# A change to a kernel

A Trainium2 kernel in Tile. Each change is traced through the code before it is run; then its result is given, and at the end why.

## The inputs

From the reference program:

~~~python
D_MODEL = 2048
BATCH = 1
SEQ = 256
DEPTH = 1
DEC_BATCH = 8
DEC_SEQ = 8
PAST_LEN = 256
PAGE_SIZE = 128
N_MEM = 256
FOX_HEADS = 8
FOX_HEAD_DIM = 128
FOX_WIDTH = FOX_HEADS * FOX_HEAD_DIM
Q_BLOCK = 128
SSD_HEADS = 16
SSD_HEAD_DIM = 64
SSD_WIDTH = SSD_HEADS * SSD_HEAD_DIM
SSD_GROUPS = 2
SSD_HEADS_PER_GROUP = SSD_HEADS // SSD_GROUPS
SSD_STATE = 128
SSD_CHUNK = 128
CONV_WIDTH = 4
CONV_DIM = SSD_WIDTH + 2 * SSD_GROUPS * SSD_STATE
MIX_WIDTH = FOX_WIDTH + SSD_WIDTH
XATTN_HEADS = 4
XATTN_HEAD_DIM = 128
XATTN_WIDTH = XATTN_HEADS * XATTN_HEAD_DIM
D_FF = 5632
FFN_RESIDUAL = 0.5
EPS = 1e-6
IN_SPLITS = (FOX_WIDTH, 2 * FOX_WIDTH, 3 * FOX_WIDTH, 3 * FOX_WIDTH + FOX_HEADS,
             3 * FOX_WIDTH + FOX_HEADS + SSD_WIDTH,
             3 * FOX_WIDTH + FOX_HEADS + SSD_WIDTH + CONV_DIM)
IN_PROJ_WIDTH = IN_SPLITS[-1] + SSD_HEADS
kernel_name = "fox_ssd_parallel_heads_macaron_decode_step"
~~~

The reference program's inputs, by name, type and shape:

~~~text
x_prompt: float32 [1, 256, 2048]
x_sample: float32 [8, 8, 2048]
cache_fox_k: float32 [1, 20, 128, 8, 128]
cache_fox_v: float32 [1, 20, 128, 8, 128]
cache_fox_logf: float32 [1, 20, 128, 8]
cache_mem_k: float32 [1, 8, 256, 4, 128]
cache_mem_v: float32 [1, 8, 256, 4, 128]
state_ssm: float32 [1, 8, 16, 64, 128]
state_conv: float32 [1, 8, 3, 1536]
page_table: int32 [8, 2]
mem_prompt: float32 [1, 256, 2048]
ffn1_norm: float32 [1, 2048]
ffn1_w_gate: float32 [1, 2048, 5632]
ffn1_w_up: float32 [1, 2048, 5632]
ffn1_w_down: float32 [1, 5632, 2048]
mix_norm: float32 [1, 2048]
w_in: float32 [1, 2048, 5656]
fox_b_f: float32 [1, 8]
fox_q_norm: float32 [1, 128]
fox_k_norm: float32 [1, 128]
conv_w: float32 [1, 4, 1536]
conv_b: float32 [1, 1536]
ssd_dt_bias: float32 [1, 16]
ssd_A_log: float32 [1, 16]
ssd_D: float32 [1, 16]
ssd_out_norm: float32 [1, 1024]
w_out: float32 [1, 2048, 2048]
xattn_norm: float32 [1, 2048]
mem_norm: float32 [1, 2048]
xattn_w_q: float32 [1, 2048, 512]
xattn_w_kv: float32 [1, 2048, 1024]
xattn_q_norm: float32 [1, 128]
xattn_k_norm: float32 [1, 128]
xattn_w_o: float32 [1, 512, 2048]
ffn2_norm: float32 [1, 2048]
ffn2_w_gate: float32 [1, 2048, 5632]
ffn2_w_up: float32 [1, 2048, 5632]
ffn2_w_down: float32 [1, 5632, 2048]
~~~

## The kernel

This version passes the check below. Parts that the changes do not touch are left out, as marked.

~~~python
from contextlib import ExitStack
import numpy as np
import concourse.bass as bass
from concourse import mybir
F32 = mybir.dt.float32
F32R = mybir.dt.float32r
I32 = mybir.dt.int32
AF = mybir.ActivationFunctionType
ALU = mybir.AluOpType
AX = mybir.AxisListType
PSUM = bass.MemoryType.PSUM
P = 128
D = 2048
KD = D // P
TP = 256
TS = 64
T = TP + TS
DFF = 5632
NF = DFF // P
FC = 4
NCH = NF // FC
H = 8
B = 8
XH = 4
NH = 16
NMEM = 256
EPS = 1e-6
NEG = -1e30
SCALE = 128.0 ** -0.5
V_G1, V_GM, V_GX, V_GE, V_G2 = 0, 16, 32, 48, 64
V_FQ, V_FK, V_XQ, V_XK = 80, 81, 82, 83
V_CW, V_CB, V_D, V_GO = 84, 132, 144, 152
V_BIAS, V_AL = 160, 161
NV = 162
# ... lines 35 to 38 left out
def constants():
# ... lines 40 to 76 left out
    c1[:, C_BM:C_BM + 8] = np.where(np.arange(8)[None, :] == (i % 64 // 8)[:, None], 1.0, 0.0)
    return c0, c1, c2
class Layer:
    def __init__(self, ctx, tc, I, O):
        self.tc, self.nc, self.I, self.O = tc, tc.nc, I, O
        self.ctx = ctx
        self.slot, self.due, self.queue, self.at, self.regs = 0, {}, [], 0, {}
    def pool(self, name, bufs=1, side=None):
        return self.tc.tile_pool(name=name, bufs=bufs, side=side, reuse_waits="tile")
    def step(self, g):
        w = next(g, 0)
        if w:
            self.due.setdefault(self.slot + w, []).append(g)
    def spawn(self, g, after=1):
        self.due.setdefault(self.slot + after, []).append(g)
    def tick(self):
        self.slot += 1
        for g in self.due.pop(self.slot, []):
            self.step(g)
        if self.queue and self.slot >= self.at:
            gap, g = self.queue.pop(0)
            self.at = self.slot + gap
            self.step(g)
    def drain(self):
        while self.due or self.queue:
            self.tick()
    def unit(self, dram):
        nc, g = self.nc, self.g
        w = g.tile([P, 1024], F32, tag="wr", name="wr", bufs=WR_BUFS)
        nc.sync.dma_start(out=w, in_=dram)
        h = g.tile([P, 1024], F32R, tag="wh", name="wh", bufs=WH_BUFS)
        nc.scalar.copy(out=h, in_=w)
        l = g.tile([P, 1024], F32R, tag="wl", name="wl", bufs=WH_BUFS)
        nc.vector.tensor_tensor(out=l, in0=w, in1=h.bitcast(F32), op=ALU.subtract)
        return h, l
    def mm3(self, out, wh, wl, xh, xl, first, last):
        mm = self.nc.tensor.matmul
        mm(out=out, lhsT=wh, rhs=xh, start=first, stop=False)
        mm(out=out, lhsT=wh, rhs=xl, start=False, stop=False)
        mm(out=out, lhsT=wl, rhs=xh, start=False, stop=last)
    def dense(self, units, xh, xl, ks, n=T):
        ps = self.ps.tile([P, 512], F32, tag="mm", name="mm", bufs=2)
        if not isinstance(xh, list):
            xh, xl = [xh[:, k, :] for k in ks], [xl[:, k, :] for k in ks]
        i = 0
        for dram in units:
            h, l = self.unit(dram)
            for u in range(8):
                k = ks[i]
                self.mm3(ps[:, :n], h[:, u * P:(u + 1) * P], l[:, u * P:(u + 1) * P], xh[k], xl[k],
                         i == 0, i == len(ks) - 1)
                i += 1
            self.tick()
        return ps
    def small(self, cols=512, name="sm"):
        return self.ps.tile([P, cols], F32, tag="sm", name=name, bufs=4)
    def long(self, name):
        return self.ps.tile([P, 512], F32, tag="acc", name=name, bufs=2)
    def split(self, h, l, x, gain=None):
        nc = self.nc
        if gain is None:
            nc.scalar.copy(out=h, in_=x)
            nc.vector.tensor_tensor(out=l, in0=x, in1=h.bitcast(F32), op=ALU.subtract)
        else:
            nc.scalar.activation(out=h, in_=x, func=AF.Identity, scale=gain)
            nc.vector.scalar_tensor_tensor(out=l, in0=x, scalar=gain, in1=h.bitcast(F32), op0=ALU.mult,
                                           op1=ALU.subtract)
    def square_into(self, acc, x, first, n=T):
        nc = self.nc
        if first:
            nc.scalar.activation(out=acc, in_=x, func=AF.Square)
        else:
            s = self.g.tile([P, T], F32, tag="sq", name="sq", bufs=2)
            nc.scalar.activation(out=s[:, :n], in_=x, func=AF.Square)
            nc.gpsimd.tensor_tensor(out=acc, in0=acc, in1=s[:, :n], op=ALU.add)
    def rstd(self, acc, count, tag="r", n=T, pool=None):
        r = (pool or self.g).tile([P, T], F32, tag=tag, name=tag, bufs=1)
        self.spawn(self.rstd_steps(r, acc, count, n))
        return r
    def rstd_steps(self, r, acc, count, n):
        nc = self.nc
        ps = self.small(name="ssq")
        nc.tensor.matmul(out=ps[:, :n], lhsT=self.ones, rhs=acc, start=True, stop=True)
        nc.scalar.activation(out=r[:, :n], in_=ps[:, :n], func=AF.Sqrt, bias=self.eps, scale=1.0 / count)
        nc.vector.reciprocal(out=r[:, :n], in_=r[:, :n])
        yield 0
    def new_x(self, pool=None):
        g = self.g
        self.xh = (pool or g).tile([P, KD, T], F32R, tag="xa", name="xh")
        self.xl = g.tile([P, KD, T], F32R, tag="xb", name="xl")
        self.acc = g.tile([P, T], F32, tag="acc", name="acc", bufs=2)
    def feed(self, m, x, gain):
        self.split(self.xh[:, m, :], self.xl[:, m, :], x, self.vec[:, gain + m:gain + m + 1])
        self.square_into(self.acc, x, m == 0)
    def ffn(self, x, wgu, wd, finish):
        nc = self.nc
        r = self.rstd(self.acc, D)
        xh, xl = self.xh, self.xl
        with self.pool("ffn", 2) as fp:
            def down(c, hh, hl):
                for mp in range(8):
                    h, l = self.unit(wd[c, mp])
                    for m2 in range(2):
                        m = 2 * mp + m2
                        ps = self.small()
                        for k in range(FC):
                            o = (m2 * FC + k) * P
                            self.mm3(ps[:, :T], h[:, o:o + P], l[:, o:o + P], hh[:, k, :], hl[:, k, :], k == 0,
                                     k == FC - 1)
                        nc.vector.scalar_tensor_tensor(out=x[:, m, :], in0=ps[:, :T], scalar=0.5, in1=x[:, m, :],
                                                       op0=ALU.mult, op1=ALU.add)
                        if c == NCH - 1:
                            finish(m)
            prev = None
            for c in range(NCH):
                hh = fp.tile([P, FC, T], F32R, tag="hh", name="hh")
                hl = fp.tile([P, FC, T], F32R, tag="hl", name="hl")
                for j in range(FC):
                    m = c * FC + j
                    pg = self.dense([wgu[0][m, 0], wgu[0][m, 1]], xh, xl, range(KD))
                    a = fp.tile([P, T], F32, tag="a", name="a")
                    nc.vector.tensor_tensor(out=a, in0=pg[:, :T], in1=r, op=ALU.mult)
                    nc.scalar.activation(out=a, in_=a, func=AF.Silu)
                    pu = self.dense([wgu[1][m, 0], wgu[1][m, 1]], xh, xl, range(KD))
                    u = fp.tile([P, T], F32, tag="u", name="u")
                    nc.vector.tensor_tensor(out=u, in0=pu[:, :T], in1=r, op=ALU.mult)
                    nc.vector.tensor_tensor(out=u, in0=u, in1=a, op=ALU.mult)
                    self.split(hh[:, j, :], hl[:, j, :], u)
                if prev is not None:
                    down(*prev)
                prev = (c, hh, hl)
            down(*prev)
    def gates_in(self, ps, r):
        u = self.h.tile([P, T], F32, tag="v", name="u", bufs=2)[:48]
        self.nc.vector.tensor_tensor(out=u, in0=ps[:48, :T], in1=r[:48], op=ALU.mult)
        return u
    def gates(self, u):
        nc, m = self.nc, self.h
        vec, sgn = self.vec, self.sgn
        R = 48
        tb = m.tile([P, 2], F32, tag="tb", name="tb")
        nc.vector.tensor_tensor(out=tb[:R, 0:1], in0=vec[:R, V_BIAS:V_BIAS + 1], in1=sgn[:R], op=ALU.mult)
        nc.scalar.activation(out=tb[32:48, 1:2], in_=vec[32:48, V_AL:V_AL + 1], func=AF.Exp)
        nc.vector.tensor_scalar(out=u, in0=u, scalar1=sgn[:R], scalar2=tb[:R, 0:1], op0=ALU.mult, op1=ALU.add)
        e = m.tile([P, T], F32, tag="qk", name="e", bufs=4)[:R]
        nc.vector.scalar_tensor_tensor(out=e, in0=u, scalar=-1.0, in1=u, op0=ALU.mult, op1=ALU.max)
        nc.scalar.activation(out=e, in_=e, func=AF.Exp, scale=-1.0)
        yield 2
        s = m.tile([P, T], F32, tag="qk", name="s", bufs=4)[:R]
# ... lines 226 to 229 left out
        s2 = m.tile([P, T], F32, tag="qk", name="s2", bufs=4)[:R]
# ... lines 231 to 243 left out
        lg = self.h.tile([P, T], F32, tag="qk", name="lg", bufs=4)
        nc.gpsimd.memset(lg[0:R], 0.0)
        nc.vector.tensor_scalar(out=lg[0:8], in0=u[0:8], scalar1=-1.0, scalar2=None, op0=ALU.mult)
        nc.sync.dma_start(out=self.O["logf"], in_=lg[0:8])
        for b in range(B):
            nc.sync.dma_start(out=self.lfp[8 * b:8 * b + 8, 256:264], in_=lg[0:8, TP + 8 * b:TP + 8 * b + 8])
        nc.vector.tensor_scalar(out=lg[32:48], in0=u[32:48], scalar1=tb[32:48, 1:2], scalar2=-1.0, op0=ALU.mult,
                                op1=ALU.mult)
        c2 = self.h.tile([P, T], F32, tag="v", name="c2", bufs=2)
# ... lines 253 to 259 left out
        for c in range(2):
            o = c * P
            nc.scalar.activation(out=st[96:112, o:o + P], in_=st[32:48, o:o + P], func=AF.Exp, scale=-1.0,
                                 bias=st[32:48, o + P - 1:o + P])
        av = st[32:48, TP:T].rearrange("p (b t) -> p b t", t=8)
        d = m.tile([P, B, 8], F32, tag="dts", name="dts")
        nc.vector.tensor_tensor(out=d[32:48], in0=av[:, :, 7:8].to_broadcast([16, B, 8]), in1=av, op=ALU.subtract)
        nc.scalar.activation(out=st[96:112, TP:T], in_=d[32:48].rearrange("p b t -> p (b t)"), func=AF.Exp)
        el = m.tile([P, 9], F32, tag="el", name="el")
        nc.scalar.activation(out=el[32:48, 0:1], in_=st[32:48, 255:256], func=AF.Exp)
        nc.scalar.activation(out=el[32:48, 1:9], in_=av[:, :, 7], func=AF.Exp)
        cd = m.tile([P, 9, 16], F32, tag="cdr", name="cdr")
        nc.vector.tensor_tensor(out=cd[32:48], in0=self.ident[32:48, 32:48].unsqueeze(1).to_broadcast([16, 9, 16]),
# ... lines 273 to 276 left out
        for k in range(3):
            n = P if k < 2 else TS
            nc.tensor.transpose(pt[:n, k * 112:(k + 1) * 112], st[0:112, k * P:k * P + n], self.ident[0:112, 0:112])
        nc.vector.tensor_copy(out=nt[:, 0:2, :], in_=pt[:, 0:224].rearrange("p (k c) -> p k c", k=2))
# ... lines 281 to 283 left out
        nc.vector.tensor_scalar(out=na[0:TS, 2, :], in0=nt[0:TS, 2, 32:48], scalar1=-1.0, scalar2=None, op0=ALU.mult)
        nc.scalar.activation(out=self.es[0:TS], in_=nt[0:TS, 2, 32:48], func=AF.Exp)
        pc = self.small(name="pcd")
        nc.tensor.matmul(out=pc[:, 0:144], lhsT=self.ones[32:48, :], rhs=cd[32:48].rearrange("p b h -> p (b h)"),
# ... lines 288 to 297 left out
        t = m.tile([P, 4, 8], F32, tag="ctt", name="ctt")
# ... lines 299 to 301 left out
    def conv(self, j, ps, r):
        nc, s, vec = self.nc, self.s, self.vec
        raw = s.tile([P, 347], F32, tag="raw", name="raw", bufs=2)
        pr = raw[:, 0:259]
        sm = raw[:, 259:347].rearrange("p (b t) -> p b t", t=11)
        nc.gpsimd.memset(raw[:, 0:3], 0.0)
        nc.gpsimd.tensor_copy(out=sm[:, :, 0:3], in_=self.spx[:, j, :, :])
        nc.vector.tensor_tensor(out=pr[:, 3:259], in0=ps[:, 0:TP], in1=r[:, 0:TP], op=ALU.mult)
        nc.vector.tensor_tensor(out=sm[:, :, 3:11], in0=ps[:, TP:T].rearrange("p (b t) -> p b t", t=8),
                                in1=r[:, TP:T].rearrange("p (b t) -> p b t", t=8), op=ALU.mult)
        nc.gpsimd.tensor_copy(out=self.cvo[:, j, 0, :], in_=pr[:, 256:259])
        nc.gpsimd.tensor_copy(out=self.cvo[:, j, 1:9, :], in_=sm[:, :, 8:11])
        a = s.tile([P, T], F32, tag="cva", name="cva", bufs=2)
        ap, as_ = a[:, 0:TP], a[:, TP:T].rearrange("p (b t) -> p b t", t=8)
        w = [vec[:, V_CW + 4 * j + i:V_CW + 4 * j + i + 1] for i in range(4)]
        cb = vec[:, V_CB + j:V_CB + j + 1]
        nc.vector.tensor_scalar(out=ap, in0=pr[:, 0:256], scalar1=w[0], scalar2=cb, op0=ALU.mult, op1=ALU.add)
        nc.vector.tensor_scalar(out=as_, in0=sm[:, :, 0:8], scalar1=w[0], scalar2=cb, op0=ALU.mult, op1=ALU.add)
        for i in range(1, 4):
            nc.vector.scalar_tensor_tensor(out=ap, in0=pr[:, i:i + 256], scalar=w[i], in1=ap, op0=ALU.mult,
                                           op1=ALU.add)
            nc.vector.scalar_tensor_tensor(out=as_, in0=sm[:, :, i:i + 8], scalar=w[i], in1=as_, op0=ALU.mult,
                                           op1=ALU.add)
        dst = self.xs[:, j, :] if j < 8 else self.bc[:, j - 8, :]
        nc.scalar.activation(out=dst, in_=a, func=AF.Silu)
    def blocks(self):
        return ((0, P), (P, P), (TP, TS))
    def bc_prep(self):
        nc, s = self.nc, self.s
        self.bn = s.tile([P, 2, 256], F32, tag="bn", name="bn")
        self.bs = s.tile([P, 256], F32, tag="bs", name="bs")
        for k, (o, n) in enumerate(self.blocks()):
            pt = self.small(name="ptb")
            for gr in range(2):
                nc.tensor.transpose(pt[:n, gr * P:(gr + 1) * P], self.bc[:, gr, o:o + n], self.ident)
            if k < 2:
                nc.scalar.copy(out=self.bn[:, k, :], in_=pt[:, 0:256])
            else:
                nc.scalar.copy(out=self.bs[0:TS], in_=pt[0:TS, 0:256])
                nc.scalar.copy(out=self.bs[TS:P], in_=pt[0:TS, 0:256])
        self.cb = s.tile([P, 2, T], F32, tag="cb", name="cb")
        self.cm, self.yo = [], []
        for gr in range(2):
            cm = s.tile([P, B, TS], F32, tag="cm", name="cm", bufs=2)
            nc.gpsimd.memset(cm, 0.0)
            self.cm.append(cm)
            dg = cm.rearrange("p b t -> p (b t)")
            dst = bass.AP(dg.tensor, dg.offset, [list(dg.ap[0]), [TS + 8, B], [1, 8]])
            nc.gpsimd.tensor_copy(out=dst, in_=self.bc[:, 2 + gr, TP:T].rearrange("p (b t) -> p b t", t=8))
        yield 1
        for gr in range(2):
# ... lines 353 to 358 left out
    def group(self, gr):
        nc, s = self.nc, self.s
        self.xdt = xdt = s.tile([P, 3, 512], F32, tag="xdt", name="xdt")
        for k, (o, n) in enumerate(self.blocks()):
            pt = self.small(name="ptx")
            for j in range(4):
# ... lines 365 to 370 left out
        for k, n in ((2, TS), (0, P), (1, P)):
            t = s.tile([P, 512], F32, tag="xde", name="xde", bufs=2)
            xe.append(t)
            nc.gpsimd.tensor_tensor(
                out=t[:n].rearrange("p (h q) -> p h q", q=64),
                in0=xdt[:n, k, :].rearrange("p (h q) -> p h q", q=64),
                in1=self.nt[:n, k, 96 + 8 * gr:104 + 8 * gr].unsqueeze(2).to_broadcast([n, 8, 64]), op=ALU.mult)
            if k == 2:
                self.xx = xx = s.tile([P, 512], F32R, tag="xx", name="xx")
                nc.scalar.copy(out=xx[0:TS], in_=t[0:TS])
                nc.vector.tensor_tensor(out=xx[TS:P], in0=t[0:TS], in1=xx[0:TS].bitcast(F32), op=ALU.subtract)
        yield 2
        sl = slice(gr * 512, (gr + 1) * 512)
        self.hs = hs = s.tile([P, 512], F32, tag="hs", name="hs")
        ps = self.small(name="pst")
        nc.tensor.matmul(out=ps, lhsT=self.bn[:, 0, gr * P:(gr + 1) * P], rhs=xe[1], start=True, stop=True)
        nc.scalar.copy(out=hs, in_=ps)
        h1 = s.tile([P, 512], F32, tag="xde", name="h1", bufs=2)
        nc.gpsimd.tensor_tensor(out=h1.rearrange("p (h q) -> p h q", q=64), in0=hs.rearrange("p (h q) -> p h q", q=64),
                                in1=self.cd[:, 0, 8 * gr:8 * gr + 8].unsqueeze(2).to_broadcast([P, 8, 64]),
                                op=ALU.mult)
        yield 1
        ps = self.small(name="pst")
        nc.tensor.matmul(out=ps, lhsT=self.bn[:, 1, gr * P:(gr + 1) * P], rhs=xe[2], start=True, stop=True)
        nc.vector.tensor_tensor(out=h1, in0=h1, in1=ps, op=ALU.add)
        nc.sync.dma_start(out=self.O["p_ssm"][:, sl], in_=h1)
    def sample_read(self, gr, b):
        nc, s = self.nc, self.s
        stt = s.tile([P, 512], F32, tag="ss", name="ss", bufs=5)
        nc.sync.dma_start(out=stt, in_=self.I["sst"][b, gr])
        yield 2
        if b == 0:
            self.pyo = self.long("pyo")
        nc.tensor.matmul(out=self.pyo[:TS], lhsT=self.cm[gr][:, b, :], rhs=stt, start=b == 0, stop=b == B - 1)
        gs = slice(gr * P, (gr + 1) * P)
        mask = self.c1[:, C_BM + b:C_BM + b + 1]
        bh = s.tile([P, P], F32R, tag="bh", name="bh", bufs=2)
        bl = s.tile([P, P], F32R, tag="bl", name="bl", bufs=2)
# ... lines 409 to 411 left out
        sv = stt.rearrange("p (h q) -> p h q", q=64)
        nc.gpsimd.tensor_tensor(
            out=sv, in0=sv, in1=self.cd[:, 1 + b, 8 * gr:8 * gr + 8].unsqueeze(2).to_broadcast([P, 8, 64]),
            op=ALU.mult)
        yield 1
        ps = self.small(name="pss")
# ... lines 418 to 421 left out
        if b == B - 1:
            yo = s.tile([P, 512], F32, tag="cm", name="yo", bufs=2)
# ... lines 424 to 428 left out
    def ssd_heads(self, j):
        nc, s = self.nc, self.s
        gr = j // 4
        e = s.tile([P, P], F32, tag="ebc", name="ebc", bufs=2)
        ws = []
        for hh in range(2):
# ... lines 435 to 438 left out
            w = s.tile([P, T], F32, tag="w", name="w", bufs=4)
# ... lines 440 to 455 left out
        py = self.small(name="py")
# ... lines 457 to 468 left out
    def gate(self, j, ps, r, between=None):
        nc = self.nc
        z = self.f.tile([P, T], F32, tag="z", name="z", bufs=2)
        nc.vector.tensor_tensor(out=z, in0=ps[:, :T], in1=r, op=ALU.mult)
        if between:
            between()
        nc.scalar.activation(out=z, in_=z, func=AF.Silu)
        y = self.xs[:, j, :]
        nc.vector.tensor_tensor(out=y, in0=y, in1=z, op=ALU.mult)
    def head_norms(self, vs, gains, outs, n=T):
        nc = self.nc
        pss = self.small(name="pss4")
        for i, v in enumerate(vs):
            s = self.g.tile([P, T], F32, tag="sq", name="sq", bufs=2)
# ... lines 483 to 486 left out
        rr = self.g.tile([P, T], F32, tag="sq", name="rr", bufs=2)
# ... lines 488 to 497 left out
    def softmax_rows(self, pool, x, n, tag):
        nc = self.nc
        mx = pool.tile([P, 4], F32, tag=tag + "mx", name=tag + "mx", bufs=2)
        for i, (src, dst) in enumerate(x):
            nc.vector.tensor_reduce(out=mx[:, i:i + 1], in_=src, axis=AX.X, op=ALU.max, negate=True)
        for i, (src, dst) in enumerate(x):
            nc.scalar.activation(out=dst, in_=src, func=AF.Exp, bias=mx[:, i:i + 1], accum_out=mx[:, 2 + i:3 + i])
        nc.vector.reciprocal(out=mx[:, 2:2 + len(x)], in_=mx[:, 2:2 + len(x)])
        for i, (src, dst) in enumerate(x):
            nc.vector.tensor_scalar(out=dst, in0=dst, scalar1=mx[:, 2 + i:3 + i], scalar2=None, op0=ALU.mult)
    def fox_heads(self, hs, qk, vv):
        gk = self.vec[:, V_FK:V_FK + 1]
        yield from self.head_norms(qk, (self.gq, gk, self.gq, gk), qk)
        yield 1
        for n, h in enumerate(hs):
            self.spawn(self.fox_prompt(h, qk[2 * n], qk[2 * n + 1], vv[n]), 1 + 2 * n)
    def fox_prompt(self, h, q, k, v):
# ... lines 515 to 521 left out
        vn = m.tile([P, TP], F32, tag="vn", name="vn", bufs=2)
# ... lines 523 to 530 left out
        l = m.tile([P, 384], F32, tag="l", name="l", bufs=2)
# ... lines 532 to 541 left out
        p = m.tile([P, 384], F32, tag="pt", name="pt", bufs=1)
# ... lines 543 to 548 left out
    def fox_past(self):
        nc, m = self.nc, self.m
        ix = m.tile([P, 2], I32, tag="ix", name="ix")
        pt = self.I["pt"]
        nc.gpsimd.dma_start(out=ix[0:64], in_=bass.AP(pt.tensor, pt.offset, [[2, 8], [0, 8], [1, 2]]))
        fx = m.tile([P, 2], F32, tag="fx", name="fx")
# ... lines 555 to 557 left out
        for j in range(2):
            iu = m.tile([P, 1], mybir.dt.uint32, tag="iu%d" % j, name="iu")
# ... lines 560 to 562 left out
    def page(self, b, j):
        if (b, j) not in self.regs:
            self.regs[b, j] = self.nc.sync.value_load(self.pgs[0:1, 2 * b + j:2 * b + j + 1], min_val=0,
                                                      max_val=self.npool - 1)
        return self.regs[b, j]
    def fox_unit(self, u):
# ... lines 569 to 573 left out
        def load_k(i):
            t = f.tile([P, 4, 264], F32, tag="kt", name="kt", bufs=4)
            for j in range(2):
                nc.sync.dma_start(
                    out=t[:, :, j * P:(j + 1) * P],
                    in_=self.I["ck"][bass.ds(self.page(b0 + i, j), 1), :, hf * 512:(hf + 1) * 512].rearrange(
                        "o d (h s) -> d (o h) s", h=4))
            o = 8 * (b0 + i)
            nc.gpsimd.tensor_copy(out=t[:, :, 256:264], in_=self.ks[:, hs, o:o + 8])
            kt.append(t)
        def load_v(i):
            t = f.tile([P, 2, 512], F32, tag="vt", name="vt", bufs=4)
            for j in range(2):
                nc.sync.dma_start(out=t[:, j, :], in_=self.I["cv"][bass.ds(self.page(b0 + i, j), 1), hf].rearrange(
                    "o s c -> s (o c)"))
            vp.append(t)
# ... lines 590 to 611 left out
        l = f.tile([P, 264], F32, tag="ls", name="ls", bufs=1)
# ... lines 613 to 615 left out
        pe = f.tile([P, 8, 8], F32, tag="pe", name="pe", bufs=1)
# ... lines 617 to 643 left out
        os_ = f.tile([P, P], F32, tag="os", name="os", bufs=1)
# ... lines 645 to 652 left out
    def mixer(self, x1):
        nc, I, O, vec = self.nc, self.I, self.O, self.vec
        xh, xl = self.xh, self.xl
        r = self.rstd(self.acc, D)
        with self.pool("m") as m:
            self.m = m
            self.c1 = m.tile([P, NC1], F32, tag="c1", name="c1")
            nc.scalar.dma_start(out=self.c1, in_=I["c1"])
            self.gq = m.tile([P, 1], F32, tag="gq", name="gq")
            nc.vector.tensor_scalar(out=self.gq, in0=vec[:, V_FQ:V_FQ + 1], scalar1=SCALE, scalar2=None, op0=ALU.mult)
            self.rowh = m.tile([P, 1], F32, tag="rowh", name="rowh")
            nc.scalar.dma_start(out=self.rowh[0:64], in_=I["rowh"])
            self.pgs = m.tile([1, 16], I32, tag="pgs", name="pgs")
            nc.scalar.dma_start(out=self.pgs, in_=I["pt"].rearrange("a b -> (a b)").unsqueeze(0))
            self.npool = I["ck"].shape[0]
            self.xs = m.tile([P, 8, T], F32, tag="xs", name="xs")
            self.fh = m.tile([P, H, T], F32R, tag="fh", name="fh")
            self.fl = m.tile([P, H, T], F32R, tag="fl", name="fl")
            self.qs = m.tile([P, H, TS], F32, tag="qs", name="qs")
            self.ks = m.tile([P, H, TS], F32, tag="ks", name="ks")
            self.vs = m.tile([P, H, P], F32, tag="vs", name="vs")
            self.acy = m.tile([P, T], F32, tag="acy", name="acy")
            self.st = m.tile([P, T], F32, tag="st", name="st")
            self.hl = m.tile([P, T], F32R, tag="hl", name="hl")
            self.nt = m.tile([P, 3, 112], F32, tag="nt", name="nt")
            self.na = m.tile([P, 3, 16], F32, tag="na", name="na")
            self.es = m.tile([P, 16], F32, tag="es", name="es")
            self.cd = m.tile([P, 9, 16], F32, tag="cdb", name="cdb")
            self.ct = m.tile([P, 4], F32, tag="ct", name="ct")
            self.lfp = m.tile([P, 264], F32, tag="lfp", name="lfp")
            self.cp = m.tile([P, 264], F32, tag="cp", name="cp")
# ... lines 684 to 686 left out
            def proj(i):
                return self.dense([I["win"][i, 0], I["win"][i, 1]], xh, xl, range(KD))
            def heads(pr):
                qk, vv = [], []
                for h in (2 * pr, 2 * pr + 1):
                    for n in range(3):
                        p = proj(13 + 3 * h + n)
                        t = hp.tile([P, T], F32, tag="qk" if n < 2 else "v", name="qkv", bufs=4 if n < 2 else 2)
                        nc.vector.tensor_tensor(out=t, in0=p[:, :T], in1=r, op=ALU.mult)
                        (qk if n < 2 else vv).append(t)
                    nc.sync.dma_start(out=O["fox_v"][h], in_=t)
                self.spawn(self.fox_heads((2 * pr, 2 * pr + 1), qk, vv))
            with self.pool("h") as hp:
                self.h = hp
                with self.pool("s") as s:
                    self.s = s
                    self.bc = s.tile([P, 4, T], F32, tag="bc", name="bc")
                    self.spx = s.tile([P, 12, B, 3], F32, tag="spx", name="spx")
                    nc.scalar.dma_start(out=self.spx, in_=I["scv"])
                    self.cvo = s.tile([P, 12, 9, 3], F32, tag="cvo", name="cvo")
# ... lines 707 to 724 left out
                with self.pool("f") as f:
                    self.f = f
                    self.qm = f.tile([P, 16, 32], F32, tag="qm", name="qm")
                    self.ptm = f.tile([P, 2, 16, 32], F32, tag="ptm", name="ptm")
                    self.pnm = f.tile([P, 4, P], F32, tag="pnm", name="pnm")
# ... lines 730 to 734 left out
                    s0 = f.tile([P, 2, 4, T], F32R, tag="s0", name="s0")
                    s1 = [None]
                    def split_y(j):
                        if j == 4:
                            s1[0] = self.g.tile([P, 2, 8, T], F32R, tag="xb", name="s1")
                        t = s0 if j < 4 else s1[0]
                        self.split(t[:, 0, j % 4, :], t[:, 1, j % 4, :], self.xs[:, j, :],
                                   vec[:, V_GO + j:V_GO + j + 1])
# ... lines 743 to 753 left out
                    yh = [(s0 if j < 4 else s1[0])[:, 0, j % 4, :] for j in range(8)]
                    yl = [(s0 if j < 4 else s1[0])[:, 1, j % 4, :] for j in range(8)]
                    ry = self.rstd(self.acy, 1024, tag="ry", pool=m)
                    self.x = x = self.g.tile([P, KD, T], F32, tag="xa", name="x2")
                    for k in range(0, KD, 4):
                        nc.scalar.dma_start(out=x[:, k:k + 4, :], in_=x1[k:k + 4].rearrange("k p t -> p k t"))
                    for mm in range(KD):
                        ps = self.dense([I["wo"][1, mm]], yh, yl, range(8))
                        t = f.tile([P, T], F32, tag="z", name="ot", bufs=2)
                        nc.vector.tensor_tensor(out=t, in0=ps[:, :T], in1=ry, op=ALU.mult)
                        nc.vector.tensor_tensor(out=x[:, mm, :], in0=x[:, mm, :], in1=t, op=ALU.add)
                    print("left", len(self.queue), len(self.due), self.slot)
                    self.drain()
            self.xr = self.tc.tile_pool(name="xr", bufs=1, side="right")
            self.xrp = self.xr.__enter__()
            self.mpc = self.tc.tile_pool(name="mem", bufs=1, side="right")
            self.mp = self.mpc.__enter__()
            self.new_x(self.xrp)
            for mm in range(KD):
                ps = self.dense([I["wo"][0, mm]], self.fh, self.fl, range(8))
                nc.vector.tensor_tensor(out=x[:, mm, :], in0=x[:, mm, :], in1=ps[:, :T], op=ALU.add)
                self.feed(mm, x[:, mm, :], V_GX)
                if mm % 4 == 0:
                    self.memory(mm // 4)
    def memory(self, q):
        nc, a = self.nc, self.mp
        if q == 0:
            self.mh = a.tile([P, KD, NMEM], F32R, tag="mh", name="mh")
            self.ml = a.tile([P, KD, NMEM], F32R, tag="ml", name="ml")
            self.macc = a.tile([P, NMEM], F32, tag="macc", name="macc")
        t = a.tile([P, 4, NMEM], F32, tag="mraw", name="mraw", bufs=1)
        nc.scalar.dma_start(out=t, in_=self.I["mem"][:, 4 * q:4 * q + 4, :])
        for i in range(4):
            k = 4 * q + i
            self.split(self.mh[:, k, :], self.ml[:, k, :], t[:, i, :], self.vec[:, V_GE + k:V_GE + k + 1])
            self.square_into(self.macc, t[:, i, :], k == 0, NMEM)
    def memory_rms(self, a):
        nc, acc = self.nc, self.macc
        self.mr = self.rstd(acc, D, tag="rm", n=NMEM, pool=a)
        self.mc = a.tile([P, 2], F32, tag="mc", name="mc")
        yield 1
        pm = self.small(name="pmr")
        for i in range(2):
            nc.tensor.matmul(out=pm[:, i:i + 1], lhsT=acc[:, i * P:(i + 1) * P], rhs=self.ones[:, 0:1], start=True,
                             stop=True)
        nc.scalar.activation(out=self.mc, in_=pm[:, 0:2], func=AF.Sqrt, bias=self.eps, scale=1.0 / D)
        nc.vector.reciprocal(out=self.mc, in_=self.mc)
    def x_sample(self, a, gi):
        nc = self.nc
        mk, mv = [], []
        def load_k(b4):
            kt = a.tile([P, 1024], F32, tag="mkv", name="mk", bufs=5)
            nc.sync.dma_start(out=kt, in_=self.I["mk"][4 * gi + b4])
            mk.append(kt.rearrange("d (h s) -> d h s", h=XH))
        def load_v(b4):
            vt = a.tile([P, 1024], F32, tag="mkv", name="mv", bufs=5)
            nc.sync.dma_start(out=vt, in_=self.I["mv"][4 * gi + b4])
            mv.append(vt)
        for b4 in range(4):
            load_k(b4)
        qm, ptm = self.xqm, self.xptm
        yield 1
        for b4 in range(4):
            dg = qm[:, b4 * 4:b4 * 4 + 4, :].rearrange("p h c -> p (h c)")
            dst = bass.AP(dg.tensor, dg.offset, [list(dg.ap[0]), [40, 4], [1, 8]])
            o = TP + (4 * gi + b4) * 8
            nc.gpsimd.tensor_copy(out=dst, in_=self.xq[:, :, o:o + 8])
        yield 1
        sc = self.long("xsc")
# ... lines 823 to 828 left out
        l = a.tile([P, NMEM], F32, tag="xl", name="xl", bufs=2)
# ... lines 830 to 842 left out
        for bb in range(2):
            for j in range(2):
                for h in range(XH):
                    for b4 in (2 * bb, 2 * bb + 1):
                        o = j * 512 + h * P
                        nc.tensor.matmul(out=po[32 * b4:32 * b4 + 32, 0:P], lhsT=ptm[:, j, b4 * 4 + h, :],
                                         rhs=mv[b4][:, o:o + P], start=h == 0 and j == 0,
                                         stop=h == XH - 1 and j == 1)
            if bb == 0:
                load_v(2)
                load_v(3)
                yield 1
        os_ = a.tile([P, P], F32, tag="xos", name="xos", bufs=1)
# ... lines 856 to 860 left out
        for b4 in range(4):
            o = TP + (4 * gi + b4) * 8
            self.split(self.ah[:, :, o:o + 8], self.al[:, :, o:o + 8], src[:, b4])
    def x_scores(self, a, h):
        nc = self.nc
# ... lines 866 to 869 left out
        l = a.tile([P, 512], F32, tag="xpl", name="xpl", bufs=2)
# ... lines 871 to 877 left out
        p = a.tile([P, 2, TP], F32, tag="xppt", name="xppt", bufs=XH)
        nc.scalar.copy(out=p.rearrange("p j t -> p (j t)"), in_=pt)
        self.pp[h] = p
    def x_values(self, h, p):
        nc = self.nc
        po = self.small(name="xpv")
        for j in range(2):
            nc.tensor.matmul(out=po[:, 0:TP], lhsT=self.vm[:, j, h * P:(h + 1) * P], rhs=p[:, j, :], start=j == 0,
                             stop=j == 1)
        self.split(self.ah[:, h, 0:TP], self.al[:, h, 0:TP], po[:, 0:TP])
    def cross(self):
        nc, I, O, vec, x = self.nc, self.I, self.O, self.vec, self.x
        xh, xl = self.xh, self.xl
        r = self.rstd(self.acc, D)
        with self.pool("xa") as a:
            gq = a.tile([P, 1], F32, tag="xgq", name="xgq")
            nc.vector.tensor_scalar(out=gq, in0=vec[:, V_XQ:V_XQ + 1], scalar1=SCALE, scalar2=None, op0=ALU.mult)
            gk = vec[:, V_XK:V_XK + 1]
            self.xq = xq = a.tile([P, XH, T], F32, tag="xq", name="xq")
            self.km = km = a.tile([P, XH, NMEM], F32, tag="km", name="km")
            self.vm = vm = a.tile([P, 2, 512], F32, tag="vm", name="vm")
            self.ah = a.tile([P, XH, T], F32R, tag="ah", name="ah")
            self.al = a.tile([P, XH, T], F32R, tag="al", name="al")
            self.xqm = a.tile([P, 16, 32], F32, tag="xqm", name="xqm")
            self.xptm = a.tile([P, 2, 16, 32], F32, tag="xptm", name="xptm")
            nc.gpsimd.memset(self.xqm, 0.0)
            nc.gpsimd.memset(self.xptm, 0.0)
            for _ in self.memory_rms(a):
                pass
            for h in range(XH):
                ps = self.dense([I["wq"][h, 0], I["wq"][h, 1]], xh, xl, range(KD))
                nc.vector.tensor_tensor(out=xq[:, h, :], in0=ps[:, :T], in1=r, op=ALU.mult)
            self.spawn(self.head_norms([xq[:, h, :] for h in range(XH)], [gq] * XH, [xq[:, h, :] for h in range(XH)]))
            self.spawn(self.x_sample(a, 0), 1)
            self.spawn(self.x_sample(a, 1), 6)
            for h in range(XH):
                ps = self.dense([I["wk"][h, 0], I["wk"][h, 1]], self.mh, self.ml, range(KD), NMEM)
                nc.vector.tensor_tensor(out=km[:, h, :], in0=ps[:, :NMEM], in1=self.mr[:, :NMEM], op=ALU.mult)
            self.spawn(self.head_norms([km[:, h, :] for h in range(XH)], [gk] * XH, [km[:, h, :] for h in range(XH)],
# ... lines 917 to 920 left out
            ps = [self.ps.tile([P, 512], F32, tag="mm", name="mmv", bufs=2) for _ in range(2)]
            for u in range(8):
                wh, wl = self.unit(I["wv"][u])
                for k2 in range(2):
                    k = 2 * u + k2
                    sl = slice(k2 * 512, (k2 + 1) * 512)
                    for i in range(2):
                        ts = slice(i * P, (i + 1) * P)
                        mm = nc.tensor.matmul
                        mm(out=ps[i], lhsT=self.mh[:, k, ts], rhs=wh[:, sl], start=k == 0, stop=False)
                        mm(out=ps[i], lhsT=self.mh[:, k, ts], rhs=wl[:, sl], start=False, stop=False)
                        mm(out=ps[i], lhsT=self.ml[:, k, ts], rhs=wh[:, sl], start=False, stop=k == KD - 1)
                self.tick()
            for h in range(XH):
                nc.sync.dma_start(out=O["mem_k"][h], in_=km[:, h, :])
            for i in range(2):
                nc.vector.tensor_scalar(out=vm[:, i, :], in0=ps[i], scalar1=self.mc[:, i:i + 1], scalar2=None,
                                        op0=ALU.mult)
                nc.sync.dma_start(out=O["mem_v"][i * P:(i + 1) * P, :], in_=vm[:, i, :])
            self.drain()
            for h in range(XH):
                self.x_values(h, self.pp[h])
            self.new_x(self.xrp)
            for mp in range(8):
                wh, wl = self.unit(I["wx"][mp])
                for m2 in range(2):
                    m = 2 * mp + m2
                    ps = self.small()
                    for k in range(XH):
                        o = (m2 * XH + k) * P
                        self.mm3(ps[:, :T], wh[:, o:o + P], wl[:, o:o + P], self.ah[:, k, :], self.al[:, k, :], k == 0,
                                 k == XH - 1)
                    nc.vector.tensor_tensor(out=x[:, m, :], in0=x[:, m, :], in1=ps[:, :T], op=ALU.add)
                    self.feed(m, x[:, m, :], V_G2)
    def run(self):
        tc, nc, I, O = self.tc, self.nc, self.I, self.O
        ctx = self.ctx
        self.g = g = ctx.enter_context(self.pool("g"))
        self.ps = ctx.enter_context(tc.tile_pool(name="ps", bufs=1, space=PSUM))
        self.c0 = c0 = g.tile([P, NC0], F32, tag="c0", name="c0")
        self.vec = g.tile([P, NV], F32, tag="vec", name="vec")
        self.ident = c0[:, C_ID:C_ID + P]
        self.ones = c0[:, C_ONE:C_ONE + P]
        self.eps = c0[:, C_EPS:C_EPS + 1]
        self.sgn = c0[:, C_SGN:C_SGN + 1]
        x1 = nc.dram_tensor("x1_scratch", (KD, P, T), F32, kind="Internal").ap()
        self.new_x()
        with self.pool("x1") as xpool:
            x = xpool.tile([P, KD, T], F32, tag="x", name="x")
            nc.sync.dma_start(out=self.vec, in_=I["vec"])
            for k0, k1 in ((0, 2), (2, 6), (6, 11), (11, 16)):
                nc.sync.dma_start(out=x[:, k0:k1, :], in_=I["x"][:, k0:k1, :])
            nc.scalar.dma_start(out=c0, in_=I["c0"])
            self.sel = g.tile([P, 28], F32R, tag="sel", name="sel")
            nc.vector.tensor_copy(out=self.sel, in_=c0[:, C_S2:C_S2 + 28])
            zero = g.tile([P, T], F32, tag="sq", name="zero", bufs=2)
            self.rs = g.tile([P, T], F32R, tag="rs", name="rs")
            nc.gpsimd.memset(zero, 0.0)
            nc.gpsimd.tensor_copy(out=self.rs, in_=zero)
            def finish(m):
                nc.scalar.dma_start(out=x1[m], in_=x[:, m, :])
                if m == 0:
                    self.new_x()
                self.feed(m, x[:, m, :], V_GM)
            for k in range(KD):
                self.split(self.xh[:, k, :], self.xl[:, k, :], x[:, k, :], self.vec[:, V_G1 + k:V_G1 + k + 1])
            for k in range(KD):
                self.square_into(self.acc, x[:, k, :], k == 0)
            self.ffn(x, (I["f1g"], I["f1u"]), I["f1d"], finish)
        self.mixer(x1)
        x = self.x
        self.cross()
        self.mpc.__exit__(None, None, None)
        def out(m):
            nc.scalar.dma_start(out=O["y"][m], in_=x[:, m, :])
        self.ffn(x, (I["f2g"], I["f2u"]), I["f2d"], out)
        self.xr.__exit__(None, None, None)
def build(tc, I, O):
    with ExitStack() as ctx:
        Layer(ctx, tc, I, O).run()
WR_BUFS, WH_BUFS = 3, 3
def lay_cols(w):
    k, m = w.shape
    return np.ascontiguousarray(w.reshape(k // P, P, m // P, P).transpose(2, 1, 0, 3).reshape(m // P, P, -1, 1024).transpose(0, 2, 1, 3))
def lay_down(w):
    return np.ascontiguousarray(w.reshape(NCH, FC, P, 8, 2, P).transpose(0, 3, 2, 4, 1, 5).reshape(NCH, 8, P, 1024))
def cols(v):
    return v.reshape(-1, P).T
def prepare(x_prompt, x_sample, cache_fox_k, cache_fox_v, cache_fox_logf, cache_mem_k, cache_mem_v, state_ssm,
            state_conv, page_table, mem_prompt, ffn1_norm, ffn1_w_gate, ffn1_w_up, ffn1_w_down, mix_norm, w_in,
            fox_b_f, fox_q_norm, fox_k_norm, conv_w, conv_b, ssd_dt_bias, ssd_A_log, ssd_D, ssd_out_norm, w_out,
            xattn_norm, mem_norm, xattn_w_q, xattn_w_kv, xattn_q_norm, xattn_k_norm, xattn_w_o, ffn2_norm,
            ffn2_w_gate, ffn2_w_up, ffn2_w_down):
    c = np.ascontiguousarray
    I = {}
    xx = np.concatenate([x_prompt[0], x_sample.reshape(TS, D)])
    I["x"] = c(xx.T.reshape(KD, P, T).transpose(1, 0, 2))
    vec = np.zeros((P, NV), np.float32)
    for o, v in ((V_G1, ffn1_norm), (V_GM, mix_norm), (V_GX, xattn_norm), (V_GE, mem_norm), (V_G2, ffn2_norm)):
        vec[:, o:o + KD] = cols(v[0])
    for o, v in ((V_FQ, fox_q_norm), (V_FK, fox_k_norm), (V_XQ, xattn_q_norm), (V_XK, xattn_k_norm)):
        vec[:, o] = v[0]
    vec[:, V_CW:V_CW + 48] = conv_w[0].reshape(4, 12, P).transpose(2, 1, 0).reshape(P, 48)
    vec[:, V_CB:V_CB + 12] = cols(conv_b[0])
    vec[:, V_D:V_D + 8] = cols(np.repeat(ssd_D[0], 64))
    vec[:, V_GO:V_GO + 8] = cols(ssd_out_norm[0])
    vec[0:8, V_BIAS] = fox_b_f[0]
    vec[32:48, V_BIAS] = ssd_dt_bias[0]
    vec[32:48, V_AL] = ssd_A_log[0]
    I["vec"] = vec
    I["c0"], I["c1"], I["c2"] = constants()
    I["rowh"] = (np.arange(64) % 8).astype(np.float32)[:, None]
    for n, g, u, d in (("f1", ffn1_w_gate, ffn1_w_up, ffn1_w_down), ("f2", ffn2_w_gate, ffn2_w_up, ffn2_w_down)):
        I[n + "g"], I[n + "u"], I[n + "d"] = lay_cols(g[0]), lay_cols(u[0]), lay_down(d[0])
    w = w_in[0]
    q, k, v, f, z, xbc, dt = np.split(w, [1024, 2048, 3072, 3080, 4104, 5640], axis=1)
    fd = np.zeros((D, P), np.float32)
    fd[:, 0:8], fd[:, 32:48] = f, dt
    order = [fd] + [xbc[:, j * P:(j + 1) * P] for j in (8, 9, 10, 11, 0, 1, 2, 3, 4, 5, 6, 7)]
    for h in range(H):
        order += [t[:, h * P:(h + 1) * P] for t in (q, k, v)]
    I["win"] = lay_cols(np.concatenate(order + [z], axis=1))
    I["wo"] = c(w_out[0].reshape(2, 8, P, KD, P).transpose(0, 3, 2, 1, 4).reshape(2, KD, P, 1024))
    I["pt"] = c(page_table)
    npool = cache_fox_k.shape[1]
    I["ck"] = c(cache_fox_k[0].transpose(0, 3, 2, 1).reshape(npool, P, 1024))
    I["cv"] = c(cache_fox_v[0].reshape(npool, P, 2, 512).transpose(0, 2, 1, 3))
    I["clf"] = c(cache_fox_logf[0].transpose(0, 2, 1).reshape(npool * H, P))
    I["sst"] = c(state_ssm[0].reshape(B, 2, 512, P).transpose(0, 1, 3, 2))
    I["scv"] = c(state_conv[0].reshape(B, 3, 12, P).transpose(3, 2, 0, 1))
    I["mem"] = c(mem_prompt[0].T.reshape(KD, P, NMEM).transpose(1, 0, 2))
    I["mk"] = c(cache_mem_k[0].transpose(0, 3, 2, 1).reshape(B, P, XH * NMEM))
    I["mv"] = c(cache_mem_v[0].reshape(B, 2, P, 512).transpose(0, 2, 1, 3).reshape(B, P, 1024))
    I["wq"] = lay_cols(xattn_w_q[0])
    I["wk"] = lay_cols(xattn_w_kv[0][:, 0:512])
    I["wv"] = c(xattn_w_kv[0][:, 512:].reshape(8, 2, P, 512).transpose(0, 2, 1, 3).reshape(8, P, 1024))
    I["wx"] = c(xattn_w_o[0].reshape(4, P, 8, 2, P).transpose(2, 1, 3, 0, 4).reshape(8, P, 1024))
    return I
OUTS = {"y": (KD, P, T), "fox_k": (H, P, T), "fox_v": (H, P, T), "logf": (8, T), "p_ssm": (P, 1024),
        "s_ssm": (B, 2, P, 512), "conv": (P, 12, 9, 3), "mem_k": (XH, P, NMEM), "mem_v": (NMEM, 512)}
def finish(o):
    c = np.ascontiguousarray
    y = o["y"].transpose(2, 0, 1).reshape(T, D)
# ... lines 1064 to 1075 left out
    mv = c(o["mem_v"].reshape(NMEM, XH, P))[None, None]
    return (hp, hs, res["p_fox_k"], res["p_fox_v"], p_lf, p_ssm, c(cv[0])[None, None], mk, mv, res["s_fox_k"],
            res["s_fox_v"], s_lf, s_ssm, c(cv[1:])[None])
def kernel(**inputs):
    import concourse.bacc as bacc
    import concourse.tile as tile
    from concourse.bass_utils import run_bass_kernel_spmd
    arrays = prepare(**{k: np.asarray(v) for k, v in inputs.items()})
    nc = bacc.Bacc("TRN2", target_bir_lowering=False, num_devices=1)
    I = {n: nc.dram_tensor(n + "_in", a.shape, mybir.dt.from_np(a.dtype), kind="ExternalInput").ap()
         for n, a in arrays.items()}
    O = {n: nc.dram_tensor(n + "_out", s, F32, kind="ExternalOutput").ap() for n, s in OUTS.items()}
    with tile.TileContext(nc) as tc:
        build(tc, I, O)
    r = run_bass_kernel_spmd(nc, [{n + "_in": a for n, a in arrays.items()}], core_ids=[0])
    return finish({n: r.results[0][n + "_out"] for n in OUTS})
~~~

## The check

Each version is built for the chip and then run in the instruction-level simulator with its race detector on. The run must end, and the outputs must be finite and agree with the reference within bounds. A version can fail by a data race, a semaphore race, a deadlock, NaN or inf, wrong values, a read of memory that it has not written, or a refusal by the build. The simulator fills memory that was never written with NaN and refuses most reads of bytes that still belong to an earlier tile. Tile gives a tile its slot at its first write; tiles of one tag take their slots in the order in which the code first writes them, while other ready work may be reordered; a deadlock over slots is found when the kernel is built. The race detector takes semaphore waits and drains, with what follows from them, as order. Queue order serves between TensorE's matmuls and transposes, except in the row-tile case below; on another engine it does not order a compute instruction's write after an earlier compute instruction's read, whatever the distance. It also counts as data races, when nothing orders them, two engines on one PSUM bank and 32-partition quadrant, reads included; two matmuls from different row tiles of one tiling mode into one bank and quadrant; and two Pool instructions in which different Q7 cores both read or both write the same 16 partitions, the cores being counted from each operand's start partition. A wait on an engine's compute instruction covers its earlier compute instructions. Most reads of SBUF or PSUM bytes last written under another tensor's name are refused, padding included.

## Change 1, to the kernel above

~~~diff
--- before.py
+++ after.py
@@ -100,10 +100,13 @@
     def drain(self):
         while self.due or self.queue:
             self.tick()
+    def load(self, dram):
+        w = self.g.tile([P, 1024], F32, tag="wr", name="wr", bufs=WR_BUFS)
+        self.nc.sync.dma_start(out=w, in_=dram)
+        return w
     def unit(self, dram):
         nc, g = self.nc, self.g
-        w = g.tile([P, 1024], F32, tag="wr", name="wr", bufs=WR_BUFS)
-        nc.sync.dma_start(out=w, in_=dram)
+        w = self.load(dram)
         h = g.tile([P, 1024], F32R, tag="wh", name="wh", bufs=WH_BUFS)
         nc.scalar.copy(out=h, in_=w)
         l = g.tile([P, 1024], F32R, tag="wl", name="wl", bufs=WH_BUFS)
@@ -114,6 +117,20 @@
         mm(out=out, lhsT=wh, rhs=xh, start=first, stop=False)
         mm(out=out, lhsT=wh, rhs=xl, start=False, stop=False)
         mm(out=out, lhsT=wl, rhs=xh, start=False, stop=last)
+    def first(self, ws, xh, xl, prepare):
+        nc, g = self.nc, self.g
+        ps = self.ps.tile([P, 512], F32, tag="mm", name="mm", bufs=2)
+        for i, w in enumerate(ws):
+            h = g.tile([P, 1024], F32R, tag="wh", name="wh", bufs=WH_BUFS)
+            l = g.tile([P, 1024], F32R, tag="wl", name="wl", bufs=WH_BUFS)
+            for u in range(8):
+                k, c = 8 * i + u, slice(u * P, (u + 2) * P)
+                prepare(k)
+                if u % 2 == 0:
+                    self.split(h[:, c], l[:, c], w[:, c])
+                self.mm3(ps[:, :T], h[:, u * P:(u + 1) * P], l[:, u * P:(u + 1) * P], xh[:, k, :], xl[:, k, :],
+                         k == 0, k == KD - 1)
+        return ps
     def dense(self, units, xh, xl, ks, n=T):
         ps = self.ps.tile([P, 512], F32, tag="mm", name="mm", bufs=2)
         if not isinstance(xh, list):
@@ -168,7 +185,7 @@
     def feed(self, m, x, gain):
         self.split(self.xh[:, m, :], self.xl[:, m, :], x, self.vec[:, gain + m:gain + m + 1])
         self.square_into(self.acc, x, m == 0)
-    def ffn(self, x, wgu, wd, finish):
+    def ffn(self, x, wgu, wd, finish, pg=None):
         nc = self.nc
         r = self.rstd(self.acc, D)
         xh, xl = self.xh, self.xl
@@ -193,11 +210,16 @@
                 hl = fp.tile([P, FC, T], F32R, tag="hl", name="hl")
                 for j in range(FC):
                     m = c * FC + j
-                    pg = self.dense([wgu[0][m, 0], wgu[0][m, 1]], xh, xl, range(KD))
+                    early = m == 0 and pg is not None
+                    if early:
+                        pu = self.dense([wgu[1][m, 0], wgu[1][m, 1]], xh, xl, range(KD))
+                    else:
+                        pg = self.dense([wgu[0][m, 0], wgu[0][m, 1]], xh, xl, range(KD))
                     a = fp.tile([P, T], F32, tag="a", name="a")
                     nc.vector.tensor_tensor(out=a, in0=pg[:, :T], in1=r, op=ALU.mult)
                     nc.scalar.activation(out=a, in_=a, func=AF.Silu)
-                    pu = self.dense([wgu[1][m, 0], wgu[1][m, 1]], xh, xl, range(KD))
+                    if not early:
+                        pu = self.dense([wgu[1][m, 0], wgu[1][m, 1]], xh, xl, range(KD))
                     u = fp.tile([P, T], F32, tag="u", name="u")
                     nc.vector.tensor_tensor(out=u, in0=pu[:, :T], in1=r, op=ALU.mult)
                     nc.vector.tensor_tensor(out=u, in0=u, in1=a, op=ALU.mult)
@@ -967,9 +989,17 @@
         self.new_x()
         with self.pool("x1") as xpool:
             x = xpool.tile([P, KD, T], F32, tag="x", name="x")
-            nc.sync.dma_start(out=self.vec, in_=I["vec"])
-            for k0, k1 in ((0, 2), (2, 6), (6, 11), (11, 16)):
-                nc.sync.dma_start(out=x[:, k0:k1, :], in_=I["x"][:, k0:k1, :])
+            warm = g.tile([P, T], F32, tag="sq", name="warm", bufs=2)
+            nc.gpsimd.memset(warm[:, 0:1], 0.0)
+            nc.scalar.activation(out=warm[:, 0:1], in_=warm[:, 0:1], func=AF.Identity)
+            nc.sync.dma_start(out=x[:, 0:1, :], in_=I["x"][:, 0:1, :])
+            nc.scalar.dma_start(out=self.vec, in_=I["vec"])
+            ws = [self.load(I["f1g"][0, 0])]
+            nc.sync.dma_start(out=x[:, 1:4, :], in_=I["x"][:, 1:4, :])
+            nc.sync.dma_start(out=x[:, 4:8, :], in_=I["x"][:, 4:8, :])
+            ws.append(self.load(I["f1g"][0, 1]))
+            nc.sync.dma_start(out=x[:, 8:12, :], in_=I["x"][:, 8:12, :])
+            nc.sync.dma_start(out=x[:, 12:16, :], in_=I["x"][:, 12:16, :])
             nc.scalar.dma_start(out=c0, in_=I["c0"])
             self.sel = g.tile([P, 28], F32R, tag="sel", name="sel")
             nc.vector.tensor_copy(out=self.sel, in_=c0[:, C_S2:C_S2 + 28])
@@ -982,11 +1012,11 @@
                 if m == 0:
                     self.new_x()
                 self.feed(m, x[:, m, :], V_GM)
-            for k in range(KD):
-                self.split(self.xh[:, k, :], self.xl[:, k, :], x[:, k, :], self.vec[:, V_G1 + k:V_G1 + k + 1])
+            pg = self.first(ws, self.xh, self.xl, lambda k: self.split(
+                self.xh[:, k, :], self.xl[:, k, :], x[:, k, :], self.vec[:, V_G1 + k:V_G1 + k + 1]))
             for k in range(KD):
                 self.square_into(self.acc, x[:, k, :], k == 0)
-            self.ffn(x, (I["f1g"], I["f1u"]), I["f1d"], finish)
+            self.ffn(x, (I["f1g"], I["f1u"]), I["f1d"], finish, pg)
         self.mixer(x1)
         x = self.x
         self.cross()
~~~

### Trace

1. The diff, hunk by hunk.
   - New `load`: takes a `wr` tile (3 slots, [128,1024] F32) and issues its SP DMA. `unit` now calls it.
   - New `first`: one PSUM tile of tag `mm` (2 bufs), two `wh` and two `wl` tiles, and 16 values of `k` with splits interleaved.
   - `ffn` gains `pg=None`. At `m == 0` with a given `pg`, the up projection comes before `a`.
   - `run` adds a `warm` tile in tag `sq`, moves `vec` to the scalar queue, cuts x into five DMAs, and loads two weight tiles early.
   - `run` replaces the split loop by `self.first(...)` and passes `pg` to the first `ffn`.

2. `load` and `unit`. The tag, shape, buffer count and queue are the same as before, and the tile returned is the tile the DMA wrote. For every ordinary `unit`, `h` is copied from `w` and `l` is `w - h`, unchanged. Neither `load` nor `first` collides with an attribute: the printed `Layer` sets `self.slot, due, queue, at, regs` and others, none of them with those names. The `first` in `mm3` and `square_into` is a local parameter.

3. Indices in `first`.
   - i=0, u=0: k=0 and c=0:256. `prepare(0)` writes xh/xl[:,0,:], `self.split(h[:, c], l[:, c], w[:, c])` writes columns 0:256, and the matmuls read columns 0:128.
   - u=1: k=1. There is no weight split, and columns 128:256 were written at u=0.
   - i=0, u=6: c=768:1024. At u=7 the slice object would be 896:1152. Is it out of bounds? It is never applied, because `if u % 2 == 0` guards its only use. The matmul at u=7 reads 896:1024, written at u=6.
   - i=1, u=0: k=8, new `h`, `l`, and `w` = ws[1], which is `I["f1g"][0, 1]`. The old `dense` used k=8 for the first 128 columns of its second unit, so the pairing matches.
   - i=1, u=7: k=15 and stop is `k == KD - 1`, true only on the last mm3. Start is true only at k=0, on the first of its three matmuls.
   The sum has 48 matmuls with the old operands in the old order, so the values do not change.

4. Operand legality. `split` with `gain=None` runs a ScalarE copy of F32 SBUF to an F32R slice, then a VectorE subtract of two SBUF inputs, both starting at partition 0. The rounding writers of the F32R matmul operands are the same kinds as in `unit`. The output `ps[:, :T]` is 320 fp32, or 1280 bytes, inside one 2 KiB bank.

5. Could another accumulation group clear this group's written bits? The Trainium skill's PSUM page says a starting matmul clears the whole bank over the quadrants written. The `mm` tile holds its own bank, and `first` issues no tick, so nothing spawned is interleaved in the code. The later `rstd_steps` matmul uses tag `sm`, another tile and thus another bank. The group is also complete, with stop at k=15, before that call.

6. PSUM slots, where `pg` lives longer. `first` takes `mm` slot 0. In `ffn`, early is true at m=0, so `pu = self.dense(...)` takes slot 1. Then `a` reads `pg` and `u` reads `pu`. At m=1 `pg = self.dense` needs slot 0, whose last reader is the `a` multiply. Does that multiply wait on something behind it? It needs `r` and `pg`. `r` comes from `rstd_steps`, which needs `acc` and an `sm` bank. None of these waits for the m=1 matmuls, so there is no cycle.

7. Is `r` written before `a` reads it? `r = self.rstd(self.acc, D)` spawns `rstd_steps` at slot+1 without running it. Had `a` directly followed `first`, `r` would have been read unwritten. The early branch runs `dense` on two units first, each ending in `self.tick()`. The first tick pops slot+1 and emits the ones matmul, the Sqrt and the reciprocal, so all of `r[:, :320]` is written in code order before the multiply. The reordering is what closes this question.

8. Branch conditions. After m=0, `pg` is reassigned, but `m == 0` is false for m=1..43, so each goes through the ordinary path. In the second `ffn`, `pg` is None at m=0: early is False, `pg` is computed, and `pu` follows under `if not early`. In the first call at m=0 the second `pu` is skipped, so no product is computed twice. Two fewer ticks occur in total. The due slots are relative, `self.slot + w`, and `at` is set from the current slot, so later generators keep their spacing.

9. `wr` slots. ws[0] and ws[1] take two of three at their DMAs. The third `load` is the first up unit and takes the free slot. The fourth needs ws[0]'s slot, released after its four ScalarE copies and four VectorE subtracts, all earlier in the code. Those need ws[0]'s own data, whose DMA is issued unconditionally. For `wh` and `wl`, h0 and h1 take two slots, the third goes to `dense`, and the fourth waits for h0's matmuls. First writes keep code order: h0 at i=0 u=0, then h1 at i=1 u=0. There is no inversion between tags.

10. x and `vec`. The DMAs cover 0:1, 1:4, 4:8, 8:12 and 12:16, which is all of 0..15 once. `prepare(k)` reads x[:, k, :] and gain column V_G1+k, and both have writers earlier in the code. The skill's DMA page says DMAs from different issuers are ordered only by completion semaphores. Here they write disjoint tiles or chunks, and each reader depends on its own writer through Tile's tracked dependency. `vec` on the ACT queue is a plain copy, as legal as `c0` on it.

11. `warm`. It takes the first `sq` slot and `zero` the second. Pool writes warm[:, 0:1], and the activation reads and writes the same one column, so no unwritten byte is read. The default bias 0 and scale 1 give a finite 0. The next `sq` tile is `s` at k=1 of `square_into`, written over 0:320 by ScalarE and then read over 0:320 by Pool. Its slot is released by the warm activation. That is a ScalarE write after ScalarE accesses, an order queue position alone does not give, but the release depends on every accessor of the old tile and Tile emits the wait. The following tile takes `zero`'s slot after its Pool copy to `rs`. All Pool accesses here start at partition 0, so cores keep their own 16 partitions.

12. Squares and later reuse. `square_into` still runs k=0..15 after all splits in the code, into the same `acc`. `finish` calls `new_x` at its m=0, after the last `dense`. The lambda's `self.xh` is therefore the first tile throughout `first`, and `ffn` captures `xh, xl` before any renewal. SBUF gets no new tag and no larger tile, so space does not change.

13. Left-out lines in bc_prep, gates, group, mixer and the others touch none of the changed names in the printed parts, and the verdict does not rest on them.

14. Weighing. No fault was found on any path. The riskiest new access is the multiply of `pg` by `r` at m=0, since `r` is written only by a deferred generator. It is closed by `pu = self.dense(...)` placed before it in the early branch, with its two ticks. Next comes the reuse of the `warm` slot, closed by the release on its accessors. The forecast is that the version passes.

Verdict before the run: it passes the check (chance of passing: 94 in 100).

### Result

The version passed the check.

## Why change 1 passed

A near version read memory that it had not written, or went out of bounds:

~~~text
RuntimeError: Attempt to read data for sbuf tensor r_237 (id: 37) accessed memory that's uninitialized
~~~

From that version to this one:

~~~diff
--- before.py
+++ after.py
@@ -211,10 +211,14 @@
                 for j in range(FC):
                     m = c * FC + j
-                    if m or pg is None:
+                    early = m == 0 and pg is not None
+                    if early:
+                        pu = self.dense([wgu[1][m, 0], wgu[1][m, 1]], xh, xl, range(KD))
+                    else:
                         pg = self.dense([wgu[0][m, 0], wgu[0][m, 1]], xh, xl, range(KD))
                     a = fp.tile([P, T], F32, tag="a", name="a")
                     nc.vector.tensor_tensor(out=a, in0=pg[:, :T], in1=r, op=ALU.mult)
                     nc.scalar.activation(out=a, in_=a, func=AF.Silu)
-                    pu = self.dense([wgu[1][m, 0], wgu[1][m, 1]], xh, xl, range(KD))
+                    if not early:
+                        pu = self.dense([wgu[1][m, 0], wgu[1][m, 1]], xh, xl, range(KD))
                     u = fp.tile([P, T], F32, tag="u", name="u")
                     nc.vector.tensor_tensor(out=u, in0=pu[:, :T], in1=r, op=ALU.mult)
~~~

The fragile place is `r` in the first `ffn`. `self.rstd(self.acc, D)` only spawns `rstd_steps`; the writes to `r` are emitted when a later `tick()` pops that generator. `first` issues no tick and runs before `r` is created, so `pg` is ready while `r` has no writer.

The passing version keeps this right with `if early: pu = self.dense([wgu[1][m, 0], wgu[1][m, 1]], xh, xl, range(KD))` ahead of the multiply `in0=pg[:, :T], in1=r`. Its first tick emits the ones matmul, the Sqrt and the reciprocal into `r[:, :n]`.

The near version used `if m or pg is None:` and kept `pu` after `a`. At m = 0 with `pg` given, no `dense` stood between the spawn and the multiply, so `r` was read unwritten. The message names `r_237` as uninitialized; the tile is named by `tag="r"`, and this multiply is its first reader in code order.

The rule comes from code and message: a tile's writer must be emitted before its reader, because dependencies are tracked from the instructions as traced, and the simulator refuses most reads of bytes never written.

On a chip. No chip run of this version is shown, and a pass in the simulator leaves that open.

The trace in hindsight. Step 7 decided it: it states that had `a` directly followed `first`, `r` would have been read unwritten, which is what the near version's message shows. Step 14 ranks the same access as riskiest.

Recounted: 16 values of k times three matmuls is 48; 320 fp32 is 1280 bytes; the two ticks missing in total are those of the gate `dense` at m = 0. 

The pass settles under the checker the reuse of the `warm` slot in step 11 and the slot order in steps 6 and 9. No step rested on left-out lines.

To carry over. When a block that ticks a deferred generator is replaced or moved ahead of the spawn, check for each tile the generator writes that a tick still lies between the spawn and the tile's first reader.
